# A change to a kernel

A Trainium2 kernel in raw Bass for eight cores. Each change is traced through the code before it is run; then its result is given, and at the end why.

## The inputs

From the reference program:

~~~python
D_MODEL = 1024
BATCH = 8
SEQ = 2048
DEPTH = 2
DEC_BATCH = 128
DEC_SEQ = 8
PAST_LEN = 16384
N_META = 16
D_CONV = D_MODEL
CONV_W = 31
D_POOL = D_MODEL
POOL_WINDOWS = (2, 4, 8, 16)
N_POOL_GROUPS = len(POOL_WINDOWS)
POOL_GC = D_POOL // N_POOL_GROUPS
POOL_MAX = max(POOL_WINDOWS)
D_FF = ((8 * D_MODEL // 3 + 127) // 128) * 128
FFN_CONV_W = 3
D_IN = 2 * D_CONV + D_POOL + 2 * D_MODEL
EPS = 1e-6
def setup_inputs(seed: int = 0) -> dict:
    key = jax.random.key(seed)
    ks = jax.random.split(key, 24)
    f32 = jnp.float32
    nrm = lambda k, shape, s: (jax.random.normal(k, shape, f32) * s)
    return {
        "x_prompt": nrm(ks[0], (BATCH, SEQ, D_MODEL), 1.0),
        "x_sample": nrm(ks[1], (DEC_BATCH, DEC_SEQ, D_MODEL), 1.0),
        "state_conv": nrm(ks[2], (DEPTH, DEC_BATCH, CONV_W - 1, D_CONV), 0.5),
        "state_pool": nrm(ks[3], (DEPTH, DEC_BATCH, POOL_MAX - 1, D_POOL), 1.0),
        "state_ffn": nrm(ks[4], (DEPTH, DEC_BATCH, FFN_CONV_W - 1, 2 * D_FF), 1.0),
        "meta_tokens": nrm(ks[5], (N_META, D_MODEL), 1.0),
        "norm1_g": 1.0 + nrm(ks[6], (DEPTH, D_MODEL), 0.02),
        "w_in": nrm(ks[7], (DEPTH, D_MODEL, D_IN), D_MODEL ** -0.5),
        "conv_dw": nrm(ks[8], (DEPTH, CONV_W, D_CONV), CONV_W ** -0.5),
        "conv_b": nrm(ks[9], (DEPTH, D_CONV), 0.02),
        "ln_g": 1.0 + nrm(ks[10], (DEPTH, D_CONV), 0.02),
        "ln_b": nrm(ks[11], (DEPTH, D_CONV), 0.02),
        "w_conv_out": nrm(ks[12], (DEPTH, D_CONV, D_MODEL), D_CONV ** -0.5),
        "w_pool": nrm(ks[13], (DEPTH, N_POOL_GROUPS, POOL_GC, POOL_GC), POOL_GC ** -0.5),
        "pool_scale": 1.0 + nrm(ks[14], (DEPTH, D_POOL), 0.02),
        "w_out": nrm(ks[15], (DEPTH, D_MODEL, D_MODEL), D_MODEL ** -0.5),
        "norm2_g": 1.0 + nrm(ks[16], (DEPTH, D_MODEL), 0.02),
        "w_up": nrm(ks[17], (DEPTH, D_MODEL, 2 * D_FF), D_MODEL ** -0.5),
        "ffn_dw": nrm(ks[18], (DEPTH, FFN_CONV_W, 2 * D_FF), FFN_CONV_W ** -0.5),
        "w_down": nrm(ks[19], (DEPTH, D_FF, D_MODEL), D_FF ** -0.5),
        "final_g": 1.0 + nrm(ks[20], (D_MODEL,), 0.02),
    }
~~~

## The kernel

This version passes the check below. Parts that the changes do not touch are left out, as marked.

~~~python
import numpy as np
from contextlib import ExitStack
import concourse.bass as bass
import concourse.mybir as mybir
from concourse.bass_utils import run_bass_kernel_spmd
F32 = mybir.dt.float32
BF16 = mybir.dt.bfloat16
AF = mybir.ActivationFunctionType
ALU = mybir.AluOpType
D = 1024
NCH = 8
SEQ = 2048
NMETA = 16
NSEQ = 16
DSEQ = 8
NS = NSEQ * DSEQ
NTOK = NMETA + SEQ + NS
DEPTH = 2
DFF = 2816
NF = 22
CW = 31
CJ = 8
PWIN = (2, 4, 8, 16)
EPS = 1e-6
NSLOT = 6
NRING = 6
TW = 510
MAXT = 1172
V_N1G, V_CB, V_LNG, V_LNB, V_PS, V_N2G, V_FG = 0, 2, 4, 6, 8, 10, 12
NVEC = 13
class Seg:
    def __init__(self, kind, lo, n, pc):
        self.kind, self.lo, self.n, self.pc = kind, lo, n, pc
class Tile:
    def __init__(self, idx, lo, n, segs):
        self.idx, self.lo, self.n, self.segs = idx, lo, n, segs
class Group:
    def __init__(self, idx, p0, pw, has_s):
        self.idx, self.p0, self.pw, self.has_s = idx, p0, pw, has_s
        self.first, self.last = idx == 0, has_s
        self.tg = pw + (NS if has_s else 0)
        self.tiles = [Tile(i, TW * i, TW, [Seg("P", TW * i, TW, 0)]) for i in range(pw // TW)]
        lo = TW * (pw // TW)
        segs = [Seg("P", lo, pw - lo, 0)] if lo < pw else []
        if has_s:
            segs.append(Seg("S", 0, NS, pw - lo))
        if segs:
            self.tiles.append(Tile(len(self.tiles), lo, pw - lo + (NS if has_s else 0), segs))
        self.nt = len(self.tiles)
        self.end = self.nt - 1
GROUPS = [Group(0, 0, 1020, False), Group(1, 1020, 1044, True)]
NPW = 3
NWIN = NPW + NSEQ
class Sig:
    def __init__(self, handle, name, old, step=1):
        self.sem, self.name, self.step = handle, name, step
        self.at = old.at if old else {}
        self.known, self.count = bool(old), 0
    def hit(self, key):
        self.count += self.step
        self.at[key] = self.count
        return self.sem
class Engine:
    def __init__(self, eng):
        self.e, self.seen = eng, {}
    def wait_ge(self, sig, key):
        v = sig.at[key] if sig.known else sig.at.get(key, 0)
        if v > self.seen.get(sig.name, 0):
            self.e.wait_ge(sig.sem, v)
            self.seen[sig.name] = v
SIGS = ("const zsq za zg cv zp pc wp gb wco ga wo ls uv ug dn "
        "sq sd sga cs zx pb sgb sgc lsq lm2 lsd lz av ag gl "
        "rs hn fha sha glu fhz shz lvar lna lu lu2 cso et pbf pm gat xo mask dcv vt1 vt gt1 gt hw hh am xd yf gam").split()
class P:
    def __init__(self, old=None):
# ... lines 76 to 78 left out
        di = lambda name, shape: nc.dram_tensor(name, shape, F32, kind="ExternalInput").ap()
        do = lambda name, shape: nc.dram_tensor(name, shape, F32, kind="ExternalOutput").ap()
        a = self.ap = {}
        a["tokens"] = di("tokens", [128, NCH * NTOK])
        a["old_conv"] = di("old_conv", [DEPTH, NSEQ, 22, D])
        a["old_pool"] = di("old_pool", [DEPTH, NSEQ, 7, D])
        a["state_conv"] = di("state_conv", [DEPTH, 128, NCH * NSEQ * 30])
        a["state_pool"] = di("state_pool", [DEPTH, 128, NCH * NSEQ * 15])
        a["state_ffn"] = di("state_ffn", [DEPTH, 128, 2 * NF * 2 * NSEQ])
        a["vectors"] = di("vectors", [128, NCH * NVEC])
        a["conv_dw"] = di("conv_dw", [DEPTH, 128, NCH * CJ * 4])
# ... lines 90 to 99 left out
        a["nfp"] = do("nfp", [DEPTH, 128, 2 * NF * 2])
        a["ncs_old"] = do("ncs_old", [DEPTH, NSEQ, 22, D])
        a["nps_old"] = do("nps_old", [DEPTH, NSEQ, 7, D])
        a["ncs"] = do("ncs", [DEPTH, 128, NCH * NS])
        a["nps"] = do("nps", [DEPTH, 128, NCH * NS])
        a["nfs"] = do("nfs", [DEPTH, 128, 2 * NF * 2 * NSEQ])
        sb = lambda name, shape, dt=BF16: es.enter_context(nc.sbuf_tensor(name, shape, dt))
        self.bank = [es.enter_context(nc.psum_tensor(f"bank{i}", [128, 512], F32)) for i in range(8)]
        self.wslot = [sb(f"wslot{i}", [128, 8, 256]) for i in range(NSLOT)]
        self.ident = sb("ident", [128, 128], F32)
        self.identb = sb("identb", [128, 128])
# ... lines 111 to 120 left out
        self.histz = [sb(f"histz{l}", [128, NCH, 15]) for l in range(DEPTH)]
        self.sffn = sb("sffn", [128, 2 * NF, 2 * NSEQ])
        self.x = sb("x", [128, NCH, MAXT], F32)
        self.hx = sb("h", [128, NCH, 2 + MAXT])
# ... lines 125 to 128 left out
        self.f = [sb(f"f{i}", [128, 512], F32) for i in range(4)]
        self.awid = awid = 30 + 1044 + NSEQ * 38
        with ExitStack() as one:
            self.cs = one.enter_context(nc.sbuf_tensor("cs", [128, NCH, MAXT], BF16))
            with ExitStack() as four:
                self.shift = [four.enter_context(nc.sbuf_tensor("shift0", [128, 4, self.awid], BF16))]
            self.pm = one.enter_context(nc.sbuf_tensor("pm", [128, NCH, MAXT], BF16))
            self.sconv = one.enter_context(nc.sbuf_tensor("sconv", [128, NCH, NSEQ * 30], BF16))
            self.spool = one.enter_context(nc.sbuf_tensor("spool", [128, NCH, NSEQ * 15], BF16))
        self.act = sb("act", [128, NF, MAXT])
        zwid = 15 + 1044 + NSEQ * 23
        with ExitStack() as two:
            sbt = lambda name, shape, dt=BF16: two.enter_context(nc.sbuf_tensor(name, shape, dt))
            self.acc = [sbt(f"acc{i}", [128, 512], F32) for i in range(4)]
            self.gl = [sbt(f"gl{i}", [128, 512], F32) for i in range(3)]
            self.accg = [sbt(f"accg{i}", [128, 512], F32) for i in range(4)]
        self.zext = [sb(f"zext{i}", [128, zwid]) for i in range(2)]
        self.pbuf = sb("pbuf", [128, 2, MAXT])
        self.sg = [sb(f"sg{i}", [128, 512], F32) for i in range(3)]
        with ExitStack() as five:
            self.shift.append(five.enter_context(nc.sbuf_tensor("shift1", [128, 4, awid], BF16)))
        self.lnA = sb("lnA", [128, MAXT], F32)
        self.lnB = sb("lnB", [128, MAXT], F32)
        self.lz = [sb("lz0", [128, 512], F32)]
        self.lnrest = sb("lnrest", [128, 4 * awid - 4 * MAXT - 1024])
        with ExitStack() as six:
            self.tailF = [six.enter_context(nc.sbuf_tensor(f"tailF{i}", [128, 2 * NF, n], F32)) for i, n in enumerate((2, 2 * NSEQ))]
        self.tailA = [sb(f"tailA{i}", [128, NCH, n], F32) for i, n in enumerate((30, NS))]
        self.tailP = [sb(f"tailP{i}", [128, NCH, n], F32) for i, n in enumerate((15, NS))]
        self.et = [sb(f"et{i}", [128, 16], F32) for i in range(2)]
        with ExitStack() as three:
            self.aful = [three.enter_context(nc.sbuf_tensor(f"aext{i}", [128, 3 + awid], BF16)) for i in range(2)]
            self.dcv = [three.enter_context(nc.sbuf_tensor(f"dcv{i}", [128, CJ * 4, 32], BF16)) for i in range(2)]
        self.aext = [b[:, 3:] for b in self.aful]
        self.lsg = [sb(f"lsg{i}", [128, 512], F32) for i in range(3)]
        self.lz += [sb(f"lz{i}", [128, 512], F32) for i in (1, 2)]
        was = old.s if old else {}
        self.s = {n: Sig(es.enter_context(nc.semaphore(f"s_{n}")), n, was.get(n)) for n in SIGS}
        dma = lambda n: Sig(es.enter_context(nc.semaphore(n)), n, was.get(n), 16)
        for n in [f"wload{i}" for i in range(NSLOT)] + ["pin", "rin0", "rin1", "xin0", "xin1", "xin2", "yout0", "yout1", "yout2", "stin", "sfin", "mout", "fout", "scopy"]:
            self.s[n] = dma(n)
        self.wload = [self.s[f"wload{i}"] for i in range(NSLOT)]
        self.rin = [self.s["rin0"], self.s["rin1"]]
        self.xin = [self.s[f"xin{i}"] for i in range(3)]
        self.yout = [self.s[f"yout{i}"] for i in range(3)]
        self.pe, self.act_e, self.dve = Engine(nc.tensor), Engine(nc.scalar), Engine(nc.vector)
        self.pool, self.sp = Engine(nc.gpsimd), Engine(nc.sync)
        self.plan = weight_plan(a)
        self.wi = {tag: i for i, (tag, _, _) in enumerate(self.plan)}
        self.bk = old.bk if old else {}
def weight_plan(a):
    plan = []
    for G in GROUPS:
        for l in range(DEPTH):
            g = G.idx
            win, wup, wdn = a["w_in"][l], a["w_up"][l], a["w_down"][l]
            for q in range(4):
                plan.append((("za", g, l, q), win[q], 8))
                plan.append((("zg", g, l, q), win[4 + q], 8))
            for q in range(4):
                plan.append((("zp", g, l, q), win[8 + q], 8))
                plan.append((("wp", g, l, q), a["w_pool"][l, q], 2))
                plan.append((("gb", g, l, q), win[16 + q], 8))
            for q in range(4):
                plan.append((("wco", g, l, q), a["w_conv_out"][l, q], 8))
                plan.append((("ga", g, l, q), win[12 + q], 8))
            for q in range(4):
                plan.append((("wo", g, l, q), a["w_out"][l, q], 8))
            for q in range(11):
                plan.append((("uv", g, l, q), wup[q], 8))
                plan.append((("ug", g, l, q), wup[11 + q], 8))
            for q in range(4):
                for r in range(3):
                    n = min(8, NF - 8 * r)
                    plan.append((("dn", g, l, q, r), wdn[q][:, 2048 * r:2048 * r + 256 * n], n))
    return plan
def xcols(G, t):
    lo = NCH * (G.p0 + t.lo)
    return slice(lo, lo + NCH * t.n)
def sview(t, G, H):
    w = H + DSEQ
    return t[:, H + G.pw:H + G.pw + NSEQ * w].rearrange("p (s w) -> p s w", w=w)
def ext(t, G, H, seg, back):
    if seg.kind == "P":
        lo = H + seg.lo - back
        return t[:, lo:lo + seg.n]
    return sview(t, G, H)[:, :, H - back:H - back + DSEQ]
def cols(b, seg):
    v = b[:, seg.pc:seg.pc + seg.n]
    return v if seg.kind == "P" else v.rearrange("p (s t) -> p s t", t=DSEQ)
def tails(G, t, H):
    out = []
    for seg in t.segs if G.last else []:
        if seg.kind == "P":
            lo = max(seg.lo, G.pw - H)
            if seg.lo + seg.n > lo:
                out.append((0, seg.pc + lo - seg.lo, seg.lo + seg.n - lo, lo - (G.pw - H)))
        else:
            out.append((1, seg.pc, seg.n, 0))
    return out
def ab_hook(G, t):
    return 12 * t + 10
def sum_unit(G, u):
    t, c = divmod(u, 12)
    return (G.tiles[t], c) if 0 <= t < G.nt and c < NCH else None
def apply_hook(G, j):
    return ab_hook(G, G.end) + 2 + j
def wins(b, w, lo, hi):
    return b.rearrange("p (n k) -> p n k", k=w)[:, :, lo:hi]
def up_cols(b, t, back):
    return b[:, 2 - back:2 - back + t.n] if len(t.segs) == 1 else wins(b[:, 0:10 * NWIN], 10, 2 - back, 10 - back)
def tile_cols(b, t):
    return b[:, 0:t.n] if len(t.segs) == 1 else wins(b[:, 0:t.n], 8, 0, 8)
def pe_program(K):
    nc, pe, S, bk = K.nc, K.pe, K.s, K.bk
    freed = {}
    ring = [0]
    def take(name):
        b = ring[0] % NRING
        ring[0] += 1
        bk[name] = b
        return b
    def norm(kind, G, l):
        for t in G.tiles:
            if (kind, "bank6") in freed or "bank6" in freed:
                pe.wait_ge(*freed["bank6"])
            for c in range(NCH):
                i = (kind, G.idx, l, t.idx, c)
                pe.wait_ge(S["sq"], i)
                nc.tensor.matmul(K.bank[6][:, 0:t.n], lhsT=K.onesD[:, :], rhs=K.sq[sq_slot(K, i)][:, 0:t.n],
                                 start=(c == 0), stop=(c == NCH - 1)).then_inc(S["zsq"].hit(i), 1)
            freed["bank6"] = (S["sd"], (kind, G.idx, l, t.idx))
    def weight(*tag):
        i = K.wi[tag]
        pe.wait_ge(K.wload[i % NSLOT], i)
        return K.wslot[i % NSLOT]
    def dense(b, w, cc, src, t, sig, key, nkc=8):
        for kc in range(nkc):
            ins = nc.tensor.matmul(K.bank[b][:, 0:t.n], lhsT=w[:, kc, 128 * cc:128 * (cc + 1)], rhs=src[:, kc, t.lo:t.lo + t.n],
                                   start=(kc == 0), stop=(kc == nkc - 1))
        ins.then_inc(S[sig].hit(key), 1)
    pe.wait_ge(S["const"], "all")
    for G in GROUPS:
        g = G.idx
        for l in range(DEPTH):
            norm("n1", G, l)
            def conv(c):
                r, w = K.shift[c % 2], K.dcv[c % 2]
                pe.wait_ge(S["dcv"], (g, l, c))
                for t in G.tiles:
                    i = (g, l, c, t.idx)
                    b = take(("cv",) + i)
                    if b in freed:
                        pe.wait_ge(*freed[b])
                    pe.wait_ge(K.rin[c % 2], (g, l, c))
                    for seg in t.segs:
                        for j in range(CJ):
                            for q in range(4):
                                ins = nc.tensor.matmul(cols(K.bank[b][32 * q:32 * q + 32, :], seg), lhsT=w[:, 4 * j + q, :],
                                                       rhs=ext(r[:, q, :], G, 30, seg, 4 * j), start=(j == 0), stop=(j == CJ - 1))
                    ins.then_inc(S["cv"].hit(i), 1)
                    freed[b] = (S["cs"], i)
            for q in range(4):
                wa, wg = weight("za", g, l, q), weight("zg", g, l, q)
                for cc in range(2):
                    c = 2 * q + cc
                    for t in G.tiles:
                        i = (g, l, c, t.idx)
                        pe.wait_ge(S["hn"], ("n1", g, l, t.idx, NCH - 1))
                        b = take(("za",) + i)
                        if b in freed:
                            pe.wait_ge(*freed[b])
                        dense(b, wa, cc, K.h, t, "za", i)
                        freed[b] = (S["glu"], i)
                        b = take(("zg",) + i)
                        if b in freed:
                            pe.wait_ge(*freed[b])
                        dense(b, wg, cc, K.h, t, "zg", i)
                        freed[b] = (S["sga"], i)
                    if c > 0:
                        conv(c - 1)
            hook = [0]
            def ln_sums():
                u = hook[0] - 2
                hook[0] += 1
                if sum_unit(G, u):
                    t, c = sum_unit(G, u)
                    i = (g, l, t.idx, c)
                    if c == 0 and t.idx > 0:
                        pe.wait_ge(S["lna"], (g, l, t.idx - 1))
                    elif c == 0 and "ln" in freed:
                        pe.wait_ge(*freed["ln"])
                        pe.wait_ge(*freed["bank6"])
                    elif c == 0:
                        pe.wait_ge(*freed["bank6"])
# ... lines 324 to 327 left out
                    nc.tensor.matmul(K.bank[7][:, 0:t.n], lhsT=K.onesD[:, :], rhs=K.sq[sq_slot(K, ("ln",) + i)][:, 0:t.n],
                                     start=(c == 0), stop=(c == NCH - 1)).then_inc(S["ls"].hit(i), 1)
                    if t.idx == G.end and c == NCH - 1:
                        freed["ln"] = freed["bank6"] = (S["lna"], (g, l, t.idx))
            for q in range(4):
# ... lines 333 to 407 left out
            def up(b, w, cc, fc, t, sig, key):
                one = len(t.segs) == 1
                for kc in range(8):
                    rhs = K.hx[:, kc, t.lo:t.lo + 2 + t.n] if one else K.hw[:, kc, :]
                    ins = nc.tensor.matmul(K.bank[b][:, 0:2 + t.n if one else 10 * NWIN], lhsT=w[:, kc, 128 * cc:128 * (cc + 1)], rhs=rhs,
                                           start=(kc == 0), stop=(kc == 7 and one))
                if not one:
                    pe.wait_ge(S["sfin"], l)
                    ins = nc.tensor.matmul(wins(K.bank[b][:, 10 * NPW:10 * NWIN], 10, 0, 2), lhsT=K.identb[:, :],
                                           rhs=wins(K.sffn[:, fc, :], 2, 0, 2), start=False, stop=True)
                ins.then_inc(S[sig].hit(key), 1)
            for q in range(11):
                wv, wg = weight("uv", g, l, q), weight("ug", g, l, q)
                for cc in range(2):
                    f = 2 * q + cc
                    for t in G.tiles:
                        i = (g, l, f, t.idx)
                        if len(t.segs) == 1:
                            pe.wait_ge(S["hn"], ("n2", g, l, t.idx, NCH - 1))
                        else:
                            pe.wait_ge(S["hw"], (g, l))
                        b = take(("uv",) + i)
                        if b in freed:
                            pe.wait_ge(*freed[b])
                        up(b, wv, cc, f, t, "uv", i)
                        freed[b] = (S["vt"], i)
                        b = take(("ug",) + i)
                        if b in freed:
                            pe.wait_ge(*freed[b])
                        up(b, wg, cc, NF + f, t, "ug", i)
                        freed[b] = (S["gt"], i)
            for q in range(4):
                ws = [weight("dn", g, l, q, r) for r in range(3)]
                for cc in range(2):
                    for t in G.tiles:
                        i = (g, l, 2 * q + cc, t.idx)
                        b = take(("dn",) + i)
                        if b in freed:
                            pe.wait_ge(*freed[b])
                        pe.wait_ge(S["am"], (g, l, NF - 1, t.idx))
                        for kc in range(NF):
                            ins = nc.tensor.matmul(K.bank[b][:, 0:t.n], lhsT=ws[kc // 8][:, kc % 8, 128 * cc:128 * (cc + 1)],
                                                   rhs=K.act[:, kc, t.lo:t.lo + t.n], start=(kc == 0), stop=(kc == NF - 1))
                        ins.then_inc(S["dn"].hit(i), 1)
                        freed[b] = (S["xd"], i)
        norm("fin", G, 0)
def sq_slot(K, key):
    return K.bk.get(("sq", key), 0)
def act_program(K):
    nc, act, S, bk = K.nc, K.act_e, K.s, K.bk
    sqs, sgs, lsgs, accs, accgs, gls = [], [], [], [], [], []
    def square(key, src, n, sig):
        i = len(sqs)
        if i >= 3:
            act.wait_ge(*sqs[i - 3])
        bk[("sq", key)] = i % 3
        nc.scalar.activation(out=K.sq[i % 3][:, 0:n], in_=src, func=AF.Square).then_inc(S[sig].hit(key[1:] if sig == "lsq" else key), 1)
        sqs.append((S["ls"], key[1:]) if sig == "lsq" else (S["zsq"], key))
    def norm(kind, G, l):
        for t in G.tiles:
            for c in range(NCH):
                i = (kind, G.idx, l, t.idx, c)
                if kind == "n1" and l == 0:
                    act.wait_ge(K.xin[t.idx], G.idx)
                elif kind == "n2":
                    act.wait_ge(S["xo"], (G.idx, l, c, t.idx))
                else:
                    act.wait_ge(S["xd"], (G.idx, l - 1 if kind == "n1" else DEPTH - 1, c, t.idx))
                square(i, K.x[:, c, t.lo:t.lo + t.n], t.n, "sq")
            act.wait_ge(S["zsq"], (kind, G.idx, l, t.idx, NCH - 1))
            if sds:
                act.wait_ge(S["rs"], sds[-1])
            i = (kind, G.idx, l, t.idx)
            nc.scalar.activation(out=K.f[0][:, 0:t.n], in_=K.bank[6][:, 0:t.n], func=AF.Sqrt,
                                 bias=K.epsc[:, 0:1]).then_inc(S["sd"].hit(i), 1)
            sds.append(i)
    def sg_take():
        i = len(sgs)
        if i >= 3:
            act.wait_ge(*sgs[i - 3])
        return i % 3
    sds = []
    act.wait_ge(S["const"], "all")
    act.wait_ge(S["pin"], "all")
    for G in GROUPS:
        g = G.idx
        for l in range(DEPTH):
            norm("n1", G, l)
            def conv_out(c):
                for t in G.tiles:
                    i = (g, l, c, t.idx)
                    act.wait_ge(S["cv"], i)
                    nc.scalar.activation(out=K.cs[:, c, t.lo:t.lo + t.n], in_=K.bank[bk.get(("cv",) + i, 0)][:, 0:t.n], func=AF.Identity,
                                         bias=K.vecs[:, c, V_CB + l:V_CB + l + 1]).then_inc(S["cs"].hit(i), 1)
            for c in range(NCH):
                for t in G.tiles:
                    i = (g, l, c, t.idx)
                    act.wait_ge(S["zg"], i)
                    s = sg_take()
                    bk[("sg", "a") + i] = s
                    nc.scalar.activation(out=K.sg[s][:, 0:t.n], in_=K.bank[bk.get(("zg",) + i, 0)][:, 0:t.n],
                                         func=AF.Sigmoid).then_inc(S["sga"].hit(i), 1)
                    sgs.append((S["glu"], i))
                if c > 0:
                    conv_out(c - 1)
            hook = [0]
            def ln_work():
                u = hook[0]
                hook[0] += 1
                if sum_unit(G, u):
                    t, c = sum_unit(G, u)
                    act.wait_ge(S["cs"], (g, l, c, t.idx))
                    square(("ln", g, l, t.idx, c), K.cs[:, c, t.lo:t.lo + t.n], t.n, "lsq")
                for t in G.tiles:
                    i = (g, l, t.idx)
                    if u == ab_hook(G, t.idx):
                        act.wait_ge(S["ls"], i + (NCH - 1,))
                        if sds:
                            act.wait_ge(S["rs"], sds[-1])
                        if t.idx > 0:
                            act.wait_ge(S["lna"], (g, l, t.idx - 1))
                        nc.scalar.activation(out=K.f[0][:, 0:t.n], in_=K.bank[6][:, 0:t.n], func=AF.Square).then_inc(S["lm2"].hit(i), 1)
                        act.wait_ge(S["lvar"], i)
                        nc.scalar.activation(out=K.f[0][:, 0:t.n], in_=K.f[1][:, 0:t.n], func=AF.Sqrt,
                                             bias=K.epsc[:, 0:1]).then_inc(S["lsd"].hit(i), 1)
                j = u - apply_hook(G, 0)
                if 0 <= j < NCH * G.nt:
                    ln_apply(j)
            def ln_apply(j):
                t, c = G.tiles[j // NCH], j % NCH
                i = (g, l, t.idx, c)
                k = len(lsgs)
                if j == 0:
                    act.wait_ge(S["cv"], (g, l, NCH - 1, G.end))
                if k >= 3:
                    act.wait_ge(*lsgs[k - 3])
                bk[("ls",) + i] = k % 3
                act.wait_ge(S["lu2"], i)
                u_ = K.f[1 + j % 3]
                gc, bc = K.vecs[:, c, V_LNG + l:V_LNG + l + 1], K.vecs[:, c, V_LNB + l:V_LNB + l + 1]
                nc.scalar.activation(out=K.lsg[k % 3][:, 0:t.n], in_=u_[:, 0:t.n], func=AF.Sigmoid, scale=gc, bias=bc)
                nc.scalar.activation(out=K.lz[k % 3][:, 0:t.n], in_=u_[:, 0:t.n], func=AF.Identity, scale=gc,
                                     bias=bc).then_inc(S["lz"].hit(i), 1)
                lsgs.append((S["cso"], i))
            if G.last and l > 0:
                act.wait_ge(S["mout"], ("nps", l - 1))
                act.wait_ge(S["fout"], ("nfs", l - 1))
            for q in range(4):
                for cc in range(2):
                    for t in G.tiles:
# ... lines 558 to 562 left out
                        if q > 0:
                            act.wait_ge(S["pc"], (g, l, c - 2, G.end))
                            if not G.last:
                                act.wait_ge(S["shz"], (g, l, c - 2))
# ... lines 567 to 606 left out
            if G.last:
                act.wait_ge(S["mout"], ("nps", l))
                if l > 0:
                    act.wait_ge(S["fout"], ("nfs", l - 1))
            late = None
            def gelu(f, t):
                i = (g, l, f, t.idx)
                k = len(gls)
                if k >= 3:
                    act.wait_ge(*gls[k - 3])
                bk[("gl",) + i] = k % 3
                act.wait_ge(S["gt"], i)
                nc.scalar.activation(out=K.gl[k % 3][:, 0:t.n], in_=K.accg[bk.get(("accg",) + i, 0)][:, 0:t.n],
                                     func=AF.Gelu_apprx_tanh).then_inc(S["gl"].hit(i), 1)
                gls.append((S["am"], i))
# ... lines 622 to 644 left out
def dve_program(K):
    nc, dve, S, bk = K.nc, K.dve, K.s, K.bk
    def norm(kind, G, l, v):
        for t in G.tiles:
            i = (kind, G.idx, l, t.idx)
            dve.wait_ge(S["sd"], i)
            if hns:
                dve.wait_ge(*hns[-1])
            nc.vector.reciprocal(out=K.f[1][:, 0:t.n], in_=K.f[0][:, 0:t.n]).then_inc(S["rs"].hit(i), 1)
            dve.wait_ge(S["rs"], i)
            for c in range(NCH):
                x = K.x[:, c, t.lo:t.lo + t.n]
                sig, key = ("yf", (G.idx, t.idx, c)) if kind == "fin" else ("hn", i + (c,))
                out, rstd = x if kind == "fin" else K.h[:, c, t.lo:t.lo + t.n], K.f[1][:, 0:t.n]
                if kind == "n2" and len(t.segs) > 1:
                    out, x, rstd = wins(K.hw[:, c, :], 10, 2, 10), wins(x, 8, 0, 8), wins(rstd, 8, 0, 8)
                nc.vector.scalar_tensor_tensor(out=out, in0=x, scalar=K.vecs[:, c, v:v + 1], in1=rstd, op0=ALU.mult,
                                               op1=ALU.mult).then_inc(S[sig].hit(key), 1)
            hns.append((S[sig], key))
    def fill(G, buf, H, hist, state, sig, key):
        if G.first:
            ins = nc.vector.memset(buf[:, 0:H], 0.0)
        else:
            ins = nc.vector.tensor_copy(out=buf[:, 0:H], in_=hist)
        if G.has_s:
            ins = nc.vector.tensor_copy(out=sview(buf, G, H)[:, :, 0:H], in_=state.rearrange("p (s r) -> p s r", r=H))
        ins.then_inc(S[sig].hit(key), 1)
    hns = []
    dve.wait_ge(S["const"], "all")
    for q in range(4):
        ins = nc.vector.tensor_copy(out=K.mask[32 * q:32 * q + 32, :], in_=K.ident[32 * q:32 * q + 32, 32 * q:32 * q + 32])
    nc.vector.memset(K.hw[:], 0.0)
    nc.vector.memset(K.hx[:, :, 0:2], 0.0)
    ins.then_inc(S["mask"].hit("all"), 1)
    dve.wait_ge(S["mask"], "all")
    dve.wait_ge(S["pin"], "all")
    for G in GROUPS:
        g = G.idx
        for l in range(DEPTH):
            if l == 0:
                for t in G.tiles:
                    dve.wait_ge(K.xin[t.idx], g)
            if G.has_s:
                dve.wait_ge(S["stin"], ("p", l))
            if G.last and l > 0:
                dve.wait_ge(S["mout"], ("nps", l - 1))
                dve.wait_ge(S["fout"], ("nfs", l - 1))
            norm("n1", G, l, V_N1G + l)
            for c in range(NCH):
                ae = K.aext[c % 2]
                if c == 0 and (g, l) != (0, 0):
                    pg, pl_ = (g, l - 1) if l else (g - 1, DEPTH - 1)
                    dve.wait_ge(S["cso"], (pg, pl_, GROUPS[pg].end, NCH - 1))
                if c > 1:
                    dve.wait_ge(S["cv"], (g, l, c - 2, G.end))
                    dve.wait_ge(K.rin[c % 2], (g, l, c - 2))
                nc.vector.tensor_tensor(out=K.dcv[c % 2][:], in0=K.mask[:].unsqueeze(1).to_broadcast([128, CJ * 4, 32]),
                                        in1=K.cw[l][:, c, :].unsqueeze(2).to_broadcast([128, CJ * 4, 32]),
                                        op=ALU.mult).then_inc(S["dcv"].hit((g, l, c)), 1)
                nc.vector.memset(K.aful[c % 2][:, 0:3], 0.0)
                if g > 0:
                    dve.wait_ge(S["sha"], (g - 1, l, c))
                if c > 1 and not G.last:
                    dve.wait_ge(S["sha"], (g, l, c - 2))
                fill(G, ae, 30, K.hista[l][:, c, :], K.sconv[:, c, :], "fha", (g, l, c))
                for t in G.tiles:
                    i = (g, l, c, t.idx)
                    dve.wait_ge(S["za"], i)
                    dve.wait_ge(S["sga"], i)
                    ba, s = K.bank[bk.get(("za",) + i, 0)], K.sg[bk.get(("sg", "a") + i, 0)]
                    for kind, pl, m, tl in tails(G, t, 30):
                        nc.vector.tensor_tensor(out=K.tailA[kind][:, c, tl:tl + m], in0=ba[:, pl:pl + m], in1=s[:, pl:pl + m], op=ALU.mult)
                    for seg in t.segs:
                        ins = nc.vector.tensor_tensor(out=ext(ae, G, 30, seg, 0), in0=cols(ba, seg), in1=cols(s, seg), op=ALU.mult)
                    ins.then_inc(S["glu"].hit(i), 1)
                if not G.last:
                    dve.wait_ge(S["glu"], (g, l, c, G.end))
                    nc.vector.tensor_copy(out=K.hista[l][:, c, :], in_=ae[:, G.pw:G.pw + 30]).then_inc(S["sha"].hit((g, l, c)), 1)
            hook = [0]
            def ln_work():
                u = hook[0]
                hook[0] += 1
                for t in G.tiles:
                    i = (g, l, t.idx)
                    if u == ab_hook(G, t.idx):
                        A, B = K.lnA[:, t.lo:t.lo + t.n], K.lnB[:, t.lo:t.lo + t.n]
                        dve.wait_ge(S["lm2"], i)
                        dve.wait_ge(S["ls"], i + (NCH - 1,))
                        dve.wait_ge(*hns[-1])
                        if t.idx > 0:
                            dve.wait_ge(S["lsd"], (g, l, t.idx - 1))
                        nc.vector.tensor_tensor(out=K.f[1][:, 0:t.n], in0=K.bank[7][:, 0:t.n], in1=K.f[0][:, 0:t.n],
                                                op=ALU.subtract).then_inc(S["lvar"].hit(i), 1)
                        dve.wait_ge(S["lsd"], i)
                        nc.vector.reciprocal(out=A, in_=K.f[0][:, 0:t.n]).then_inc(S["lu"].hit(("A",) + i), 1)
                        dve.wait_ge(S["lu"], ("A",) + i)
# ... lines 741 to 743 left out
                if 0 <= j < NCH * G.nt:
# ... lines 745 to 750 left out
                    elif j == 0:
                        dve.wait_ge(S["lna"], (g, l, G.end))
                    u_ = K.f[1 + j % 3]
                    nc.vector.tensor_tensor(out=u_[:, 0:t.n], in0=K.cs[:, c, t.lo:t.lo + t.n], in1=K.lnA[:, t.lo:t.lo + t.n],
# ... lines 755 to 766 left out
            for q in range(4):
                for cc in range(2):
                    c = 2 * q + cc
                    if q > 0:
                        dve.wait_ge(S["pc"], (g, l, c - 2, G.end))
                        if not G.last:
                            dve.wait_ge(S["shz"], (g, l, c - 2))
# ... lines 774 to 780 left out
                    if not G.last:
                        dve.wait_ge(S["zx"], (g, l, c, G.end))
                        nc.vector.tensor_copy(out=K.histz[l][:, c, :], in_=K.zext[cc][:, G.pw:G.pw + 15]).then_inc(S["shz"].hit((g, l, c)), 1)
                for cc in range(2):
                    for t in G.tiles:
# ... lines 786 to 829 left out
            if G.last:
                dve.wait_ge(S["mout"], ("nps", l))
            dve.wait_ge(S["xo"], (g, l, NCH - 1, G.end))
            if not G.first:
                dve.wait_ge(S["hh"], (g - 1, l))
                nc.vector.tensor_copy(out=K.hx[:, :, 0:2], in_=K.hh[l][:])
            norm("n2", G, l, V_N2G + l)
            if not G.last:
                dve.wait_ge(S["hn"], ("n2", g, l, G.end, NCH - 1))
                nc.vector.tensor_copy(out=K.hh[l][:], in_=K.hx[:, :, G.pw:G.pw + 2]).then_inc(S["hh"].hit((g, l)), 1)
            else:
                t = G.tiles[-1]
# ... lines 842 to 846 left out
            def tap(side, name, fc, t, back, sig, key):
                a = tile_cols(K.acc[bk.get(("acc",) + key, 0)] if name == "acc" else K.accg[bk.get(("accg",) + key, 0)], t)
                nc.vector.scalar_tensor_tensor(out=a, in0=up_cols(K.bank[bk.get((side,) + key, 0)], t, back),
                                               scalar=K.fw[l][:, fc, 2 - back:3 - back], in1=a, op0=ALU.mult,
                                               op1=ALU.add).then_inc(S[sig].hit(key), 1)
# ... lines 852 to 862 left out
            for d in range(NCH):
                for t in G.tiles:
# ... lines 865 to 867 left out
                    nc.vector.tensor_tensor(out=x, in0=K.bank[bk.get(("dn",) + i, 0)][:, 0:t.n], in1=x, op=ALU.add).then_inc(S["xd"].hit(i), 1)
            dve.wait_ge(S["xd"], (g, l, NCH - 1, G.end))
        norm("fin", G, 0, V_FG)
pbfs = []
def pool_program(K):
    nc, pool, S = K.nc, K.pool, K.s
    P_ = nc.gpsimd
# ... lines 875 to 892 left out
    def load_weight(i):
        tag, src, nkc = K.plan[i]
        if i >= NSLOT:
            kind, g, l, q = K.plan[i - NSLOT][0][0:4]
            pool.wait_ge(S[kind], (g, l, 2 * q + 1, GROUPS[g].end))
        P_.dma_start(out=K.wslot[i % NSLOT][:, 0:nkc, :].rearrange("p c n -> p (c n)"),
                     in_=src[:, 0:256 * nkc]).then_inc(K.wload[i % NSLOT].hit(i), 16)
    units = [(g, l, f, t) for g in range(len(GROUPS)) for l in range(DEPTH) for f in range(NF) for t in GROUPS[g].tiles]
    place = {(g, l, f, t.idx): n for n, (g, l, f, t) in enumerate(units)}
    done = [0]
    def gate(n):
        g, l, f, t = units[n]
        i = (g, l, f, t.idx)
        pool.wait_ge(S["vt"], i)
        pool.wait_ge(S["gl"], i)
        P_.tensor_tensor(out=K.act[:, f, t.lo:t.lo + t.n], in0=K.acc[K.bk.get(("acc",) + i, 0)][:, 0:t.n],
                         in1=K.gl[K.bk.get(("gl",) + i, 0)][:, 0:t.n], op=ALU.mult).then_inc(S["am"].hit(i), 1)
    def gate_before(i):
        if i < NSLOT:
            return
        kind, g, l, q = K.plan[i - NSLOT][0][0:4]
        if kind in ("uv", "ug"):
            last = place[(g, l, 2 * q + 1, GROUPS[g].end)]
        elif kind == "dn" and q == 0:
            last = place[(g, l, NF - 1, GROUPS[g].end)] + 1
        else:
            return
        while done[0] < last:
            gate(done[0])
            done[0] += 1
    for i, (tag, _, _) in enumerate(K.plan):
        kind, g, l, q = tag[0:4]
        if i == 2:
            pool.wait_ge(K.xin[0], 0)
        if (kind, q) == ("zg", 1) and GROUPS[g].has_s:
            pg, pl_ = (g, l - 1) if l else (g - 1, DEPTH - 1)
            if pg >= 0:
                pool.wait_ge(S["dn"], (pg, pl_, NCH - 1, GROUPS[pg].end))
            P_.dma_start(out=K.sconv[:].rearrange("p c n -> p (c n)"), in_=K.ap["state_conv"][l]).then_inc(S["stin"].hit(("c", l)), 16)
            P_.dma_start(out=K.spool[:].rearrange("p c n -> p (c n)"), in_=K.ap["state_pool"][l]).then_inc(S["stin"].hit(("p", l)), 16)
            P_.dma_start(out=K.sffn[:].rearrange("p c n -> p (c n)"), in_=K.ap["state_ffn"][l]).then_inc(S["sfin"].hit(l), 16)
        gate_before(i)
        load_weight(i)
    while done[0] < len(units):
        gate(done[0])
        done[0] += 1
def sp_program(K):
    nc, sp, S, a = K.nc, K.sp, K.s, K.ap
    v3 = lambda t: t.rearrange("p c n -> p (c n)")
    def load_x(G, t):
        if G.idx > 0 and t.idx <= GROUPS[G.idx - 1].end:
            sp.wait_ge(K.yout[t.idx], G.idx - 1)
        nc.sync.dma_start(out=K.x[:, :, t.lo:t.lo + t.n], in_=a["tokens"][:, xcols(G, t)].rearrange("p (c n) -> p c n", n=t.n)
                          ).then_inc(K.xin[t.idx].hit(G.idx), 16)
    nc.sync.dma_start(out=v3(K.vecs[:]), in_=a["vectors"][:, :]).then_inc(S["pin"].hit("vecs"), 16)
    for l in range(DEPTH):
        nc.sync.dma_start(out=v3(K.cw[l][:]), in_=a["conv_dw"][l]).then_inc(S["pin"].hit(("cw", l)), 16)
        nc.sync.dma_start(out=v3(K.fw[l][:]), in_=a["ffn_dw"][l]).then_inc(S["pin"].hit("all"), 16)
    load_x(GROUPS[0], GROUPS[0].tiles[0])
    sp.wait_ge(K.wload[1], 1)
    load_x(GROUPS[0], GROUPS[0].tiles[1])
    for G in GROUPS:
        g = G.idx
        if g > 0:
            for t in G.tiles:
                load_x(G, t)
        wid = 30 + G.pw + (NSEQ * 38 if G.has_s else 0)
        for l in range(DEPTH):
            if G.first:
                sp.wait_ge(S["glu"], (g, l, 0, G.end))
                nc.sync.dma_start(out=a["ncs_old"][l], in_=a["old_conv"][l]).then_inc(S["scopy"].hit(("c", l)), 16)
                nc.sync.dma_start(out=a["nps_old"][l], in_=a["old_pool"][l]).then_inc(S["scopy"].hit(("p", l)), 16)
            for c in range(NCH):
                if c > 1:
                    sp.wait_ge(S["cv"], (g, l, c - 2, G.end))
                sp.wait_ge(S["fha"], (g, l, c))
                sp.wait_ge(S["glu"], (g, l, c, G.end))
                for q in range(4):
                    for sh in range(4):
                        nc.sync.dma_start(out=K.shift[c % 2][32 * sh:32 * sh + 32, q, 0:wid],
                                          in_=K.aful[c % 2][32 * q:32 * q + 32, 3 - sh:3 - sh + wid]).then_inc(K.rin[c % 2].hit((g, l, c)), 16)
            if G.last:
                nc.sync.dma_start(out=a["ncp"][l], in_=v3(K.tailA[0][:])).then_inc(S["mout"].hit(("ncp", l)), 16)
                nc.sync.dma_start(out=a["ncs"][l], in_=v3(K.tailA[1][:])).then_inc(S["mout"].hit(("ncs", l)), 16)
                sp.wait_ge(S["zx"], (g, l, NCH - 1, G.end))
                nc.sync.dma_start(out=a["npp"][l], in_=v3(K.tailP[0][:])).then_inc(S["mout"].hit(("npp", l)), 16)
                nc.sync.dma_start(out=a["nps"][l], in_=v3(K.tailP[1][:])).then_inc(S["mout"].hit(("nps", l)), 16)
                sp.wait_ge(S["ag"], (g, l, NF - 1, G.end))
                nc.sync.dma_start(out=a["nfp"][l], in_=v3(K.tailF[0][:])).then_inc(S["fout"].hit(("nfp", l)), 16)
                nc.sync.dma_start(out=a["nfs"][l], in_=v3(K.tailF[1][:])).then_inc(S["fout"].hit(("nfs", l)), 16)
        for t in G.tiles:
            sp.wait_ge(S["yf"], (g, t.idx, NCH - 1))
            nc.sync.dma_start(out=a["y"][:, xcols(G, t)].rearrange("p (c n) -> p c n", n=t.n), in_=K.x[:, :, t.lo:t.lo + t.n]
                              ).then_inc(K.yout[t.idx].hit(g), 16)
    sp.wait_ge(S["scopy"], ("p", DEPTH - 1))
    sp.wait_ge(S["mout"], ("nps", DEPTH - 1))
    sp.wait_ge(S["fout"], ("nfs", DEPTH - 1))
    for t in GROUPS[-1].tiles:
        sp.wait_ge(K.yout[t.idx], GROUPS[-1].idx)
def emit(old=None):
    K = P(old)
    pe_program(K)
    act_program(K)
    pbfs.clear()
    dve_program(K)
    pool_program(K)
    sp_program(K)
    K.es.close()
    return K
def build():
    return emit(emit(None)).nc
def kernel(x_prompt, x_sample, state_conv, state_pool, state_ffn, meta_tokens,
           norm1_g, w_in, conv_dw, conv_b, ln_g, ln_b, w_conv_out, w_pool, pool_scale,
           w_out, norm2_g, w_up, ffn_dw, w_down, final_g):
    n = 8
    f = lambda v: np.ascontiguousarray(np.asarray(v, dtype=np.float32))
    def chunks(v):
        v = f(v)
        lead, (r, c) = v.shape[:-2], v.shape[-2:]
        v = np.moveaxis(v.reshape(lead + (r, c // 128, 128)), -1, -3)
        return f(np.swapaxes(v, -1, -2).reshape(lead + (128, c // 128 * r)))
    def blocks(w):
        w = f(w)
        d, r, c = w.shape
        return f(w.reshape(d, r // 128, 128, c // 256, 256).transpose(0, 3, 2, 1, 4).reshape(d, c // 256, 128, r // 128 * 256))
    def unchunk(v, r):
        lead = v.shape[:-2]
        v = v.reshape(lead + (128, -1, r))
        return np.moveaxis(v, -3, -1).swapaxes(-3, -2).reshape(lead + (r, -1))
# ... lines 1022 to 1034 left out
    for b in range(n):
        m = dict(shared)
        own = slice(NSEQ * b, NSEQ * (b + 1))
        xa = np.concatenate([mt, xp[b], xs[own].reshape(NS, D)])
        m["tokens"] = np.concatenate([chunks(xa[lo:lo + k]) for lo, k in tiles], axis=1)
        m["old_conv"], m["old_pool"] = f(sc[:, own, 8:30]), f(sp[:, own, 8:15])
        m["state_conv"] = chunks(sc[:, own].reshape(DEPTH, NSEQ * 30, D))
        m["state_pool"] = chunks(sp[:, own].reshape(DEPTH, NSEQ * 15, D))
        m["state_ffn"] = chunks(sf[:, own].reshape(DEPTH, NSEQ * 2, 2 * DFF))
        in_maps.append(m)
    nc = build()
# ... lines 1046 to 1048 left out
    for b in range(n):
        ya = np.concatenate([unchunk(r[b]["y"][:, NCH * lo:NCH * (lo + k)], k) for lo, k in tiles])
        yp.append(ya[NMETA:NMETA + SEQ])
        ys.append(ya[NMETA + SEQ:].reshape(NSEQ, DSEQ, D))
        ncp.append(unchunk(r[b]["ncp"], 30))
        npp.append(unchunk(r[b]["npp"], 15))
        nfp.append(unchunk(r[b]["nfp"], 2))
        ncs.append(np.concatenate([r[b]["ncs_old"], unchunk(r[b]["ncs"], NS).reshape(DEPTH, NSEQ, DSEQ, D)], axis=2))
        nps.append(np.concatenate([r[b]["nps_old"], unchunk(r[b]["nps"], NS).reshape(DEPTH, NSEQ, DSEQ, D)], axis=2))
        nfs.append(unchunk(r[b]["nfs"], 2 * NSEQ).reshape(DEPTH, NSEQ, 2, 2 * DFF))
    return (np.stack(yp), np.concatenate(ys), np.stack(ncp, axis=1), np.stack(npp, axis=1), np.stack(nfp, axis=1),
            np.concatenate(ncs, axis=1), np.concatenate(nps, axis=1), np.concatenate(nfs, axis=1))
~~~

## The check

Each version is built for the chip and then run in the instruction-level simulator with its race detector on. The run must end, and the outputs must be finite and agree with the reference within bounds. A version can fail by a data race, a semaphore race, a deadlock, NaN or inf, wrong values, a read of memory that it has not written, or a refusal by the build. The simulator fills memory that was never written with NaN and refuses most reads of bytes that still belong to an earlier tile. The race detector takes semaphore waits and drains, with what follows from them, as order. Queue order serves between TensorE's matmuls and transposes, except in the row-tile case below; on another engine it does not order a compute instruction's write after an earlier compute instruction's read, whatever the distance. It also counts as data races, when nothing orders them, two engines on one PSUM bank and 32-partition quadrant, reads included; two matmuls from different row tiles of one tiling mode into one bank and quadrant; and two Pool instructions in which different Q7 cores both read or both write the same 16 partitions, the cores being counted from each operand's start partition. A wait on an engine's compute instruction covers its earlier compute instructions. Most reads of SBUF or PSUM bytes last written under another tensor's name are refused, padding included.

## Change 1, to the kernel above

~~~diff
--- before.py
+++ after.py
@@ -453,6 +453,12 @@
         norm("fin", G, 0)
 def sq_slot(K, key):
     return K.bk.get(("sq", key), 0)
+def shifted(queue, K, G, l, c, groups):
+    wid = 30 + G.pw + (NSEQ * 38 if G.has_s else 0)
+    for q in groups:
+        for sh in range(4):
+            queue.dma_start(out=K.shift[c % 2][32 * sh:32 * sh + 32, q, 0:wid],
+                            in_=K.aful[c % 2][32 * q:32 * q + 32, 3 - sh:3 - sh + wid]).then_inc(K.rin[c % 2].hit((G.idx, l, c)), 16)
 def act_program(K):
     nc, act, S, bk = K.nc, K.act_e, K.s, K.bk
     sqs, sgs, lsgs, accs, accgs, gls = [], [], [], [], [], []
@@ -508,6 +514,11 @@
                     nc.scalar.activation(out=K.sg[s][:, 0:t.n], in_=K.bank[bk.get(("zg",) + i, 0)][:, 0:t.n],
                                          func=AF.Sigmoid).then_inc(S["sga"].hit(i), 1)
                     sgs.append((S["glu"], i))
+                if c > 1:
+                    act.wait_ge(S["cv"], (g, l, c - 2, G.end))
+                act.wait_ge(S["fha"], (g, l, c))
+                act.wait_ge(S["glu"], (g, l, c, G.end))
+                shifted(nc.scalar, K, G, l, c, (2, 3))
                 if c > 0:
                     conv_out(c - 1)
             hook = [0]
@@ -956,7 +967,6 @@
         if g > 0:
             for t in G.tiles:
                 load_x(G, t)
-        wid = 30 + G.pw + (NSEQ * 38 if G.has_s else 0)
         for l in range(DEPTH):
             if G.first:
                 sp.wait_ge(S["glu"], (g, l, 0, G.end))
@@ -967,10 +977,7 @@
                     sp.wait_ge(S["cv"], (g, l, c - 2, G.end))
                 sp.wait_ge(S["fha"], (g, l, c))
                 sp.wait_ge(S["glu"], (g, l, c, G.end))
-                for q in range(4):
-                    for sh in range(4):
-                        nc.sync.dma_start(out=K.shift[c % 2][32 * sh:32 * sh + 32, q, 0:wid],
-                                          in_=K.aful[c % 2][32 * q:32 * q + 32, 3 - sh:3 - sh + wid]).then_inc(K.rin[c % 2].hit((g, l, c)), 16)
+                shifted(nc.sync, K, G, l, c, (0, 1))
             if G.last:
                 nc.sync.dma_start(out=a["ncp"][l], in_=v3(K.tailA[0][:])).then_inc(S["mout"].hit(("ncp", l)), 16)
                 nc.sync.dma_start(out=a["ncs"][l], in_=v3(K.tailA[1][:])).then_inc(S["mout"].hit(("ncs", l)), 16)
~~~

### Trace

1. The diff, hunk by hunk.
   - Hunk 1 adds `shifted(queue, K, G, l, c, groups)`. It copies `K.aful[c % 2]` into `K.shift[c % 2]` for the given q groups and calls `K.rin[c % 2].hit((G.idx, l, c))` per copy.
   - Hunk 2 puts three waits (`cv` of c-2, `fha`, `glu`) and `shifted(nc.scalar, ..., (2, 3))` into the ScalarE c loop, before `conv_out(c - 1)`.
   - Hunk 3 drops `wid` from `sp_program`.
   - Hunk 4 replaces the 16 SP copies per c by `shifted(nc.sync, ..., (0, 1))`.

2. Are the operands and coverage unchanged? `wid` is rebuilt by the same expression; `sp_program` has no other printed use of it. SP takes q = 0, 1 and ScalarE q = 2, 3, four `sh` each: 8 + 8 = 16 copies into disjoint regions `[32*sh:32*sh+32, q, 0:wid]`. Shapes and names are those of the old loop. The Trainium skill's page on DMA says a plain copy issued from ACT uses hardware descriptor generation just as one from SP does, so the issuing queue is legal. This closes.

3. Are the sources and destinations guarded on the new queue? The copies read `aful[c % 2]`, whose history columns end with `fha` and whose body ends with `glu` at `G.end`; ScalarE now waits for both. The old `shift[c % 2]` contents are read by the matmuls of conv(c-2), ended by `cv` of `(g, l, c - 2, G.end)`, also waited on. For c = 0 and 1 of a later layer, ScalarE has already passed `conv_out(7)` of the previous layer on the way (`ln_apply` at j = 0 waits for `cv` of c = 7). The data waits are therefore in place, provided that the completion waits on `rin` hold the right values.

4. Can ScalarE block itself at the new place? At c = 0 it waits for `glu (0,0,0,1)`. DVE produces this from `za` (TensorE) and `sga`, and ScalarE has issued both `sga` activations before the wait. TensorE's za/zg for c = 0 need no conv. So the waits at c = 0 are met, and likewise at c = 1, since TensorE issues za/zg of c = 1 before conv(0). No cycle arises from these three waits themselves.

5. What values do the `rin` waits now carry? `Sig.hit` does `self.count += self.step; self.at[key] = self.count`. The count runs in emission order, not execution order. `emit` calls `pe_program`, `act_program`, `dve_program`, `pool_program`, `sp_program` in that order. Formerly only `sp_program` hit `rin`, in the order in which the copies run: 16 copies of 16 = 256 per (g, l, c). Now two programs hit the same Sig under the same keys.

6. The count by hand for `rin0`, which serves c = 0, 2, 4, 6. There are 2 groups and 2 layers, so 4 x 4 = 16 keys.
   - `act_program` hits 8 copies x 16 = 128 per key. It sets (0,0,0) to 128, (0,0,2) to 256, (0,0,4) to 384, and the last key (1,1,6) to 16 x 128 = 2048.
   - `sp_program` then continues from 2048. The first key (0,0,0) is overwritten: 2048 + 128 = 2176. Then (0,0,2) becomes 2304, and (1,1,6) becomes 4096.
   - `rin1` behaves alike with c = 1, 3, 5, 7: (0,0,1) ends at 2176.
   
   The real total stays 16 x 256 = 4096, equal to the previous total.

7. Which value does TensorE read? `build` is `emit(emit(None))`. The second emission takes `self.at = old.at`, the same dictionary, with `known` true and `count` 0. `pe_program` runs first in the second emission, before any new hit, so `sig.at[(0,0,0)]` is what the first emission left: 2176. `Engine.wait_ge` compares this with `seen`, 0, and emits `wait_ge(rin0, 2176)` for conv(0).

8. Can `rin0` reach 2176 before conv(0) finishes? Before c = 2, ScalarE and SP each issue 8 copies for c = 0: together 16 x 16 = 256 on `rin0`. The copies of c = 1 go to `rin1`. The next hits of `rin0` are for c = 2:
   - SP does `sp.wait_ge(S["cv"], (g, l, c - 2, G.end))` with c = 2, that is `cv (0,0,0,1)`.
   - ScalarE does the same wait before `shifted` at c = 2, and even earlier waits for `cv (0,0,0,0)` in `conv_out(0)` at c = 1.
   
   `cv (0,0,0,*)` is incremented only by conv(0)'s matmuls, which follow the wait for 2176. So `rin0` stands at 256 for ever.

9. Do the other engines offer a way out? DVE at c = 2 waits for `cv (0,0,0,1)` too, before anything else of that c. Its following `K.rin[c % 2]` wait would read the ScalarE value 128 from the second emission's act pass, since `dve_program` is emitted after `act_program` and before `sp_program`. That value is below the 256 that the slot needs, so it would let DVE rewrite `aful` or run on increments of either queue. But DVE never gets there, because the `cv` wait stands in front. Pool's weight loads wait for later za/zg keys, and some lines of `pool_program` are left out; every printed hit of `rin` is in ScalarE's and SP's streams, so nothing else raises it.

10. Does the `seen` cache hide the wait? On TensorE `K.rin[0]` has not been waited on before conv(0), so `seen` has no entry for it and 2176 > 0 emits the wait. Order of arrival at it: TensorE completes za/zg of c = 0, then of c = 1, then calls conv(0), waits for `dcv (0,0,0)` (met) and then for `rin0`. Ring banks: four for c = 0, two for the first tile of c = 1; the second tile reuses the first two, freed by `glu` and `sga` of c = 0. conv(0) takes the next bank, freed by c = 0's second tile as well. TensorE does reach the wait.

11. Weighing. The data accesses and queue choice are sound. The low DVE value of step 9 is a possible race, but lies behind a wait that never passes. The wait of TensorE for 2176 on `rin0` with only 256 attainable is certain on every schedule and comes first, in group 0, layer 0, conv(0). The forecast is that TensorE, ScalarE, DVE and SP stop, all held by conv(0).

Verdict before the run: it deadlocks (chance of passing: 2 in 100).

### Result

The version deadlocked.

~~~text
DeadlockException: Deadlock detected!
simulate(): machine quiescent with 5 timeline(s) still parked — deadlock:
  Core 0: PE waits for ACT, ACT waits for PE.
  Core 0: PE is stuck at I-149 (EventSemaphore, just before kernel.py:287): rin0 (Sem167) is 256 and must be >= 2176. ACT I-16309 (DMACopy, kernel.py:460) would add 16, but comes 10 instructions after I-16299, where ACT is stuck; 239 more instructions would add to it.
  Core 0: ACT is stuck at I-16299 (EventSemaphore, just before kernel.py:506): s_cv (Sem104) is 0 and must be >= 1. PE I-181 (Matmult, kernel.py:287) would add 1, but comes 32 instructions after I-149, where PE is stuck; 79 more instructions would add to it.
  Core 0: PL is stuck at I-25165 (EventSemaphore, just before kernel.py:909): s_za (Sem102) is 4 and must be >= 8. PE I-225 (Matmult, kernel.py:267) would add 1, but comes 76 instructions after I-149, where PE is stuck; 75 more instructions would add to it.
  Core 0: DVE is stuck at I-20776 (EventSemaphore, just before kernel.py:712): s_cv (Sem104) is 0 and must be >= 2. PE I-181 (Matmult, kernel.py:287) would add 1, but comes 32 instructions after I-149, where PE is stuck; 79 more instructions would add to it.
  Core 0: SP is stuck at I-26345 (EventSemaphore, just before kernel.py:460): s_cv (Sem104) is 0 and must be >= 2. PE I-181 (Matmult, kernel.py:287) would add 1, but comes 32 instructions after I-149, where PE is stuck; 79 more instructions would add to it.
~~~

## Trying a fix

Steps 5 to 8 found this fault: PE stands before kernel.py:287 with rin0 at 256 against 2176, since `act_program` counts 2048 before SP's first key. Step 9's 128 on DVE is the same slip. Each queue needs its own semaphore and count, and both readers must wait for both.

~~~diff
--- before.py
+++ after.py
@@ -166,8 +166,9 @@
         self.s = {n: Sig(es.enter_context(nc.semaphore(f"s_{n}")), n, was.get(n)) for n in SIGS}
         dma = lambda n: Sig(es.enter_context(nc.semaphore(n)), n, was.get(n), 16)
-        for n in [f"wload{i}" for i in range(NSLOT)] + ["pin", "rin0", "rin1", "xin0", "xin1", "xin2", "yout0", "yout1", "yout2", "stin", "sfin", "mout", "fout", "scopy"]:
+        for n in [f"wload{i}" for i in range(NSLOT)] + ["pin", "rin0", "rin1", "xin0", "xin1", "xin2", "yout0", "yout1", "yout2", "stin", "sfin", "mout", "fout", "scopy", "rina0", "rina1"]:
             self.s[n] = dma(n)
         self.wload = [self.s[f"wload{i}"] for i in range(NSLOT)]
         self.rin = [self.s["rin0"], self.s["rin1"]]
+        self.rina = [self.s["rina0"], self.s["rina1"]]
         self.xin = [self.s[f"xin{i}"] for i in range(3)]
         self.yout = [self.s[f"yout{i}"] for i in range(3)]
@@ -282,4 +283,5 @@
                         pe.wait_ge(*freed[b])
                     pe.wait_ge(K.rin[c % 2], (g, l, c))
+                    pe.wait_ge(K.rina[c % 2], (g, l, c))
                     for seg in t.segs:
                         for j in range(CJ):
@@ -454,10 +456,10 @@
 def sq_slot(K, key):
     return K.bk.get(("sq", key), 0)
-def shifted(queue, K, G, l, c, groups):
+def shifted(queue, sigs, K, G, l, c, groups):
     wid = 30 + G.pw + (NSEQ * 38 if G.has_s else 0)
     for q in groups:
         for sh in range(4):
             queue.dma_start(out=K.shift[c % 2][32 * sh:32 * sh + 32, q, 0:wid],
-                            in_=K.aful[c % 2][32 * q:32 * q + 32, 3 - sh:3 - sh + wid]).then_inc(K.rin[c % 2].hit((G.idx, l, c)), 16)
+                            in_=K.aful[c % 2][32 * q:32 * q + 32, 3 - sh:3 - sh + wid]).then_inc(sigs[c % 2].hit((G.idx, l, c)), 16)
 def act_program(K):
     nc, act, S, bk = K.nc, K.act_e, K.s, K.bk
@@ -519,5 +521,5 @@
                 act.wait_ge(S["fha"], (g, l, c))
                 act.wait_ge(S["glu"], (g, l, c, G.end))
-                shifted(nc.scalar, K, G, l, c, (2, 3))
+                shifted(nc.scalar, K.rina, K, G, l, c, (2, 3))
                 if c > 0:
                     conv_out(c - 1)
@@ -710,4 +712,5 @@
                     dve.wait_ge(S["cv"], (g, l, c - 2, G.end))
                     dve.wait_ge(K.rin[c % 2], (g, l, c - 2))
+                    dve.wait_ge(K.rina[c % 2], (g, l, c - 2))
                 nc.vector.tensor_tensor(out=K.dcv[c % 2][:], in0=K.mask[:].unsqueeze(1).to_broadcast([128, CJ * 4, 32]),
                                         in1=K.cw[l][:, c, :].unsqueeze(2).to_broadcast([128, CJ * 4, 32]),
@@ -978,5 +981,5 @@
                 sp.wait_ge(S["fha"], (g, l, c))
                 sp.wait_ge(S["glu"], (g, l, c, G.end))
-                shifted(nc.sync, K, G, l, c, (0, 1))
+                shifted(nc.sync, K.rin, K, G, l, c, (0, 1))
             if G.last:
                 nc.sync.dma_start(out=a["ncp"][l], in_=v3(K.tailA[0][:])).then_inc(S["mout"].hit(("ncp", l)), 16)
~~~

Each of the four semaphores gains 128 per key in one stream, so conv(0) waits for 128 on `rin0` and 128 on `rina0`, both attainable. Later copies follow `cv` and `fha`, hence both readers' waits. The new risks are two more semaphores, where `rin0` is only Sem167, and ScalarE's wait for `glu` before `conv_out`; in group 1 the banks that `za` and `zg` need are freed by an earlier iteration's `cs`. A pass is expected. Chance of passing: 94 in 100.

The patched version passed the check.

The pass confirms that the deadlock is gone; the patched version was not run on a chip. The patch cures the fault and keeps the split over two queues, at the price of two semaphores. Two wordings need correction. "both readers must wait for both": TensorE must; DVE's `cv` wait in front already follows TensorE's waits. In group 1, `cs` frees only three of the six banks of `za` and `zg` from c = 2 on; `glu` and `sga` free the others.

## Why change 1 failed

`Sig.hit` numbers increments in the order in which the Python emits them: `self.count += self.step`, `self.at[key] = self.count`. Such a number fits the run if the increments counted up to it come before the later ones, as they do here while one program makes them all. Before the change `sp_program` alone hit `rin`, in the order in which its copies run, and that protected these waits.

The rule is in the code. A chip would hang too, since the wait cannot be met there either; the Trainium skill's page on hangs names unsatisfiable semaphore waits.

The trace in hindsight. The forecast was right. Steps 5 to 8 decided it. One claim is found false, the race of step 9.

Step 11 lists four stopped engines; the message parks Pool as well, at `s_za` 4 of 8, in line with step 9.

Step 9 is false where it says that DVE's wait of 128 would let it rewrite `aful` too early, and step 11 repeats this as a possible race. The `cv` wait in front of it already gives the order: conv(c - 2) raises `s_cv` only after TensorE's own `rin` wait, which 2176 makes stricter than the 256 of the copies of c = 0. The low value therefore opens no way to rewrite `aful` while its copies still read it. In the patched version both of DVE's waits carry the right count, and the `cv` wait still covers them.

In step 3 the passage through `conv_out(7)` rests on a left-out call; the printed `ln_apply` wait on `cv` of c = 7 carries the point only if the left-out lines call `ln_work`.

To carry over. When a change lets a second engine's program increment a semaphore whose wait values are counted in emission order, recount the values that each waiter is given, across both emissions, against what the semaphore can hold at that point of the run.
